# A change to a kernel

A Trainium2 kernel in Tile. Each change is traced through the code before it is run; then its result is given, and at the end why.

## The inputs

From the reference program:

~~~python
D_MODEL = 1024
BATCH = 1
SEQ = 512
DEPTH = 1
GRID_W = 64
NA_HEADS = 16
NA_HEAD_DIM = 64
ATTN_W = NA_HEADS * NA_HEAD_DIM
WIN_R = 8
WIN_C = 16
SSD_EXPAND = 2
D_INNER = SSD_EXPAND * D_MODEL
SSD_HEAD_DIM = 64
SSD_HEADS = D_INNER // SSD_HEAD_DIM
SSD_GROUPS = 8
HEADS_PER_GROUP = SSD_HEADS // SSD_GROUPS
D_STATE = 128
CONV_K = 5
CHUNK = 128
CONV_CH = D_INNER + 2 * SSD_GROUPS * D_STATE
NORM_GROUP = D_INNER // SSD_GROUPS
D_FF = 4 * D_MODEL
N_BRANCH = 2
N_IN = 3 * ATTN_W + D_INNER + CONV_CH + 2 * SSD_HEADS + N_BRANCH * D_MODEL
DN_ALPHA = (2 * DEPTH) ** 0.25
DN_BETA = (8 * DEPTH) ** -0.25
LN_EPS = 1e-5
RMS_EPS = 1e-5
kernel_name = "hybrid_natten_ssd_deepnorm_encoder"
~~~

The reference program's inputs, by name, type and shape:

~~~text
x: float32 [1, 512, 1024]
ln0_g: float32 [1024]
ln0_b: float32 [1024]
w_in: float32 [1, 1024, 11328]
conv_w: float32 [1, 5, 4096]
conv_b: float32 [1, 4096]
a_log: float32 [1, 2, 32]
dt_bias: float32 [1, 2, 32]
d_skip: float32 [1, 32]
ssd_norm_w: float32 [1, 2048]
rpb: float32 [1, 16, 15, 31]
w_attn_br: float32 [1, 1024, 1024]
w_ssd_br: float32 [1, 2048, 1024]
b_gate: float32 [1, 2048]
w_o: float32 [1, 1024, 1024]
ln1_g: float32 [1, 1024]
ln1_b: float32 [1, 1024]
w_ff1: float32 [1, 1024, 4096]
w_ff2: float32 [1, 4096, 1024]
ln2_g: float32 [1, 1024]
ln2_b: float32 [1, 1024]
~~~

## The kernel

This version passes the check below. Parts that the changes do not touch are left out, as marked.

~~~python
from contextlib import ExitStack
import numpy as np
import concourse.bass as bass
import concourse.tile as tile
from concourse import mybir
from concourse._compat import with_exitstack
F32 = mybir.dt.float32
F32R = mybir.dt.float32r
I32 = mybir.dt.int32
AF = mybir.ActivationFunctionType
ALU = mybir.AluOpType
PSUM = bass.MemoryType.PSUM
DRAM = bass.MemoryType.DRAM
P = 128
S = 512
D = 1024
NT = S // P
KD = D // P
D_INNER = 2048
D_FF = 4096
NH = 16
HD = 64
GW = 64
G = 8
HPG = 4
SH = 32
CT = 32
OFF_Q, OFF_K, OFF_V, OFF_Z = 0, 1024, 2048, 3072
OFF_X, OFF_B, OFF_C, OFF_DT, OFF_G = 5120, 7168, 8192, 9216, 9280
ALPHA = 2.0 ** 0.25
EPS = 1e-5
RPB_W = 48
BANKS = {"mm": 2, "tr": 2, "cb": 1, "yd": 1, "so": 2}
PC_CW = 0
PC_CB = PC_CW + CT * 5
PC_BG = PC_CB + CT
PC_NW = PC_BG + 16
# ... lines 38 to 41 left out
PC_N = PC_B1 + KD
CC_ID = 0
CC_TF = 128
CC_TB = 256
CC_MI = 384
CC_M0 = 640
CC_N = 896
@with_exitstack
def encoder_layer(ctx, tc, x, w_in, w_attn_br, w_ssd_br, w_o, w_ff1, w_ff2, pcols, rows64,
                  d_skip, ln_rows, rpb_pad, consts, lmask, out, dbg=None):
    nc = tc.nc
    def dump(name, ap):
        if dbg is not None and name in dbg:
            nc.sync.dma_start(dbg[name], ap)
    cp = ctx.enter_context(tc.tile_pool(name="cp", bufs=1))
    wp = ctx.enter_context(tc.tile_pool(name="wp", bufs=2))
    dp = ctx.enter_context(tc.tile_pool(name="dp", bufs=1, space=DRAM))
    psx = ctx.enter_context(tc.tile_pool(name="psx", bufs=1, space=PSUM))
    def split_weights(parts, nk, ncol, name, hi, lo, eng=nc.vector, pool=None, after=None):
        st = (pool or wp).tile([P, nk, ncol], F32, tag="ws", name=f"ws_{name}")
        c = 0
        for src, r0, c0, n in parts:
# ... lines 64 to 75 left out
    def weights(parts, nk, ncol, name, eng=nc.vector, pool=None, after=None):
        hi = (pool or wp).tile([P, nk, ncol], F32R, tag="wh", name=f"wh_{name}")
        lo = (pool or wp).tile([P, nk, ncol], F32R, tag="wl", name=f"wl_{name}")
        return split_weights(parts, nk, ncol, name, hi, lo, eng, pool, after)
    def mm3(o, lh, ll, rh, rl, start, stop):
        nc.tensor.matmul(o, lh, rh, start=start, stop=False)
        nc.tensor.matmul(o, ll, rh, start=False, stop=False)
        nc.tensor.matmul(o, lh, rl, start=False, stop=stop)
    def rsqrt(pool, v, n, name, keep=None):
        vh = pool.tile([P, n], F32, tag="rs_v", bufs=2, name=f"rs_v_{name}")
        nc.vector.tensor_scalar(out=vh, in0=v, scalar1=EPS, scalar2=None, op0=ALU.add)
        vn = pool.tile([P, n], F32, tag="rs_n", bufs=2, name=f"rs_n_{name}")
        nc.vector.tensor_scalar(out=vn, in0=vh, scalar1=-0.5, scalar2=None, op0=ALU.mult)
        y = pool.tile([P, n], F32, tag="rs_y", bufs=2, name=f"rs_y_{name}") if keep is None else keep
        nc.vector.tensor_scalar(out=y.bitcast(I32), in0=vh.bitcast(I32), scalar1=-0.5,
                                scalar2=float(0x5F3759DF), op0=ALU.mult, op1=ALU.add)
        t = pool.tile([P, n], F32, tag="rs_t", bufs=2, name=f"rs_t_{name}")
        for _ in range(3):
# ... lines 94 to 102 left out
    def layer_norm_core(pool, src, dst, name, keep=None):
        st = pool.tile([P, 2, 6], F32, tag="ln_st", bufs=2, name=f"ln_st_{name}")
        for j in range(2):
            nc.vector.bn_stats(st[:, j, :], src[:, j * 512 : (j + 1) * 512])
        mv, y = keep or (pool.tile([P, 2], F32, tag="ln_mv", bufs=2, name=f"ln_mv_{name}"), None)
        nc.vector.bn_aggr(mv, st)
        r = rsqrt(pool, mv[:, 1:2], 1, name, y)
        nc.vector.tensor_scalar(out=dst, in0=src, scalar1=mv[:, 0:1], scalar2=r, op0=ALU.subtract,
                                op1=ALU.mult)
    hpool = tc.tile_pool(name="hT", bufs=1, reuse_waits="tile")
    xpool = hpool.__enter__()
    hTh = xpool.tile([P, KD, S], F32R, name="hTh")
    hTl = xpool.tile([P, KD, S], F32R, name="hTl")
    ysacc = xpool.tile([P, KD, S], F32, name="ysacc")
    gc = tc.tile_pool(name="gc", bufs=1, reuse_waits="tile")
    gcp = gc.__enter__()
    pa = tc.tile_pool(name="pa", bufs=1, reuse_waits="tile")
    pap = pa.__enter__()
    xts = []
    cst = cp.tile([P, CC_N], F32, name="cst")
    pc = cp.tile([P, PC_N], F32, name="pc")
    for t in range(NT):
        xt = pap.tile([P, D], F32, name=f"xt{t}")
# ... lines 126 to 133 left out
    ones = gcp.tile([P, P], F32, name="ones")
    nc.vector.memset(ones, 1.0)
    eps = cp.tile([P, 1], F32, name="eps")
    nc.vector.memset(eps, EPS)
    warm = cp.tile([P, 1], F32, name="warm")
    nc.scalar.activation(warm, eps, AF.Sqrt)
    def to_channels(xn, t0, nt, gcol, bcol, dsth, dstl, pool, name):
        for k in range(KD):
            tp = psx.tile([P, nt, P], F32, tag="tr", bufs=BANKS["tr"], name=f"tp_{name}_{k}")
            for t in range(nt):
                nc.tensor.transpose(tp[:, t, :], xn[t][:, k * P : (k + 1) * P], ident)
            v = pool.tile([P, nt * P], F32, tag="tc_v", bufs=2, name=f"tc_{name}_{k}")
            nc.scalar.activation(v, tp, AF.Identity, bias=pc[:, bcol + k : bcol + k + 1],
                                 scale=pc[:, gcol + k : gcol + k + 1])
            sl = slice(t0 * P, (t0 + nt) * P)
            nc.vector.tensor_copy(dsth[:, k, sl], v)
            nc.vector.tensor_tensor(out=dstl[:, k, sl], in0=v, in1=dsth[:, k, sl].bitcast(F32),
                                    op=ALU.subtract)
    last = {}
    def in_turn(f, *args, **kw):
        e = f.__self__
        with tc.issue_after(last[e]) if e in last else ExitStack():
            last[e] = f(*args, **kw).ins
    v_, a_ = nc.vector, nc.scalar
    sts = [pap.tile([P, 2, 6], F32, name=f"ln0_st{t}") for t in range(NT)]
    mv = cp.tile([P, NT, 2], F32, name="ln0_mv")
    rs = cp.tile([P, NT, 2], F32, name="ln0_rs")
    ln0 = [(mv[:, t, 0:1], rs[:, t, 0:1]) for t in range(NT)]
    xns = [pap.tile([P, D], F32, name=f"xn{t}") for t in range(NT)]
    dtps = psx.tile([P, S], F32, tag="cb", bufs=BANKS["cb"], name="ps_dt")
    wdt = weights([(w_in, 0, OFF_DT, 64)], KD, 64, "dt", nc.gpsimd, pap)
    banks = (("so", "so", "yd", "tr"), ("tr", "mm", "mm", "so"))
    for t2 in range(2):
        toks = (2 * t2, 2 * t2 + 1)
# ... lines 168 to 173 left out
        vh = pap.tile([P, 2], F32, name=f"ln0_v{t2}")
        in_turn(a_.activation, vh, mv[:, pr, 1], AF.Sqrt, bias=eps)
        nv = pap.tile([P, 2], F32, name=f"ln0_n{t2}")
        in_turn(v_.tensor_scalar, out=nv, in0=mv[:, pr, 1], scalar1=EPS, scalar2=-0.5, op0=ALU.add,
                op1=ALU.mult)
        y = rs[:, pr, 0]
        in_turn(v_.reciprocal, y, vh)
        in_turn(v_.tensor_tensor, out=vh, in0=y, in1=y, op=ALU.mult)
        in_turn(v_.tensor_tensor, out=vh, in0=vh, in1=nv, op=ALU.mult)
        in_turn(v_.scalar_tensor_tensor, out=y, in0=vh, scalar=1.5, in1=y, op0=ALU.add, op1=ALU.mult)
        in_turn(v_.scalar_tensor_tensor, out=rs[:, pr, 1], in0=mv[:, pr, 0], scalar=-1.0, in1=y,
                op0=ALU.mult, op1=ALU.mult)
        halves = (slice(0, 512), slice(512, D))
        for t in toks:
            for c in halves:
                if t % 2 == 0:
                    in_turn(v_.tensor_scalar, out=xns[t][:, c], in0=xts[t][:, c],
                            scalar1=mv[:, t, 0:1], scalar2=rs[:, t, 0:1], op0=ALU.subtract,
                            op1=ALU.mult)
                else:
                    in_turn(a_.activation, xns[t][:, c], xts[t][:, c], AF.Identity,
                            scale=rs[:, t, 0:1], bias=rs[:, t, 1:2])
        tps = [psx.tile([P, 2, 2, P], F32, tag=b, bufs=BANKS[b], name=f"tp_h0_{t2}_{i}")
               for i, b in enumerate(banks[t2])]
# ... lines 198 to 204 left out
        after = []
        for half, tpx in enumerate((tps0, tps)):
            sl = slice(half * 256, (half + 1) * 256)
            for k in range(KD):
                v = pap.tile([P, 2 * P], F32, tag="tc_v", bufs=6, name=f"tc_h0_{half}_{k}")
                ins = nc.scalar.activation(v, tpx[k // 2][:, k % 2], AF.Identity,
                                           bias=pc[:, PC_B0 + k : PC_B0 + k + 1],
                                           scale=pc[:, PC_G0 + k : PC_G0 + k + 1])
                if half and k in (0, 5):
                    after.append(ins.ins)
                eng = nc.gpsimd if k % 2 and half == 0 else nc.vector
                nc.vector.tensor_copy(hTh[:, k, sl], v)
                eng.tensor_tensor(out=hTl[:, k, sl], in0=v, in1=hTh[:, k, sl].bitcast(F32),
                                  op=ALU.subtract)
            for k in range(KD):
                mm3(dtps[:64, sl], wdt[0][:, k, :], wdt[1][:, k, :], hTh[:, k, sl], hTl[:, k, sl],
                    k == 0, k == KD - 1)
    dump("hTh", hTh.bitcast(F32))
    def project(ps, w, col, width=P):
        wh, wl = w
        for k in range(KD):
            mm3(ps, wh[:, k, col : col + width], wl[:, k, col : col + width], hTh[:, k, :],
                hTl[:, k, :], k == 0, k == KD - 1)
    def group_weights(g, after=None, eng=None):
        wb = weights([(w_in, 0, OFF_B + g * P, P), (w_in, 0, OFF_C + g * P, P)], KD, 256, f"bc{g}",
                     nc.gpsimd if eng is None else eng, after=after)
        wx = weights([(w_in, 0, OFF_X + g * 256, 256)], KD, 256, f"x{g}", nc.gpsimd)
        return wb, wx
    w0 = group_weights(0, after, (nc.gpsimd, nc.vector))
    nc.sync.dma_start(cst[:, P:CC_N], consts[:, P:CC_N])
    r64 = gcp.tile([P, 2, 64], F32, name="r64")
    nc.sync.dma_start(r64, rows64.partition_broadcast(P))
    msk = gcp.tile([P, HPG, P], I32, name="msk")
    nc.sync.dma_start(msk, lmask)
    dsk = gcp.tile([P, SH], F32, name="dsk")
    nc.sync.dma_start(dsk, d_skip.partition_broadcast(P))
    pa.__exit__(None, None, None)
    sm = tc.tile_pool(name="sm", bufs=1, side="right", reuse_waits="tile")
    smp = sm.__enter__()
    dtT = smp.tile([64, S], F32, tag="tT", name="dtT")
    nc.scalar.activation(dtT, dtps[:64], AF.Copy)
    tp = psx.tile([P, NT, 64], F32, tag="tr", bufs=BANKS["tr"], name="tp_dt")
    for c in range(NT):
        nc.tensor.transpose(tp[:, c, :], dtT[:, c * P : (c + 1) * P], ident[:64, :64])
    def s64(name):
        return smp.tile([P, NT, 64], F32, name=name)
    xb = s64("xb")
    nc.vector.tensor_tensor(out=xb, in0=tp, in1=r64[:, 0:1, :].to_broadcast([P, NT, 64]), op=ALU.add)
    ab = s64("ab")
    nc.scalar.activation(ab, xb, AF.Abs)
    ee = ab
    ins = nc.scalar.activation(ee, ab, AF.Exp, scale=-1.0)
    rr = s64("rr")
    nc.vector.tensor_scalar(out=rr, in0=ee, scalar1=2.0, scalar2=None, op0=ALU.add)
    nc.vector.reciprocal(rr, rr)
    ss = s64("ss")
# ... lines 261 to 266 left out
    for n in (15, 13, 11, 9, 7, 5, 3):
        nc.vector.scalar_tensor_tensor(out=pp.rearrange(f2), in0=pp.rearrange(f2), scalar=1.0 / n,
                                       in1=uu.rearrange(f2), op0=ALU.add, op1=ALU.mult)
    nc.vector.tensor_scalar(out=ss, in0=ss, scalar1=2.0, scalar2=None, op0=ALU.mult)
    nc.vector.scalar_tensor_tensor(out=pp.rearrange(f2), in0=pp.rearrange(f2), scalar=1.0,
                                   in1=ss.rearrange(f2), op0=ALU.add, op1=ALU.mult)
    dt = gcp.tile([P, NT, 64], F32, name="dt")
    nc.vector.scalar_tensor_tensor(out=dt.rearrange(f2), in0=xb.rearrange(f2), scalar=0.0,
                                   in1=pp.rearrange(f2), op0=ALU.max, op1=ALU.add)
    ea = smp.tile([P, 64], F32, name="ea")
    with tc.issue_after(ins.ins):
        nc.scalar.activation(ea, r64[:, 1, :], AF.Exp)
    nc.vector.tensor_scalar(out=ea, in0=ea, scalar1=-1.0, scalar2=None, op0=ALU.mult)
# ... lines 280 to 286 left out
    er = ab
    nc.scalar.activation(er, ln, AF.Exp, scale=-1.0)
    nc.vector.tensor_tensor(out=er, in0=er, in1=dl, op=ALU.mult)
    nc.vector.scalar_tensor_tensor(out=ln.rearrange(f2), in0=er.rearrange(f2), scalar=-1.0,
                                   in1=ln.rearrange(f2), op0=ALU.add, op1=ALU.add)
    pcs = psx.tile([P, 2, NT, 64], F32, tag="cb", bufs=BANKS["cb"], name="pcs")
    acs_ps = pcs[:, 0, :, :]
# ... lines 294 to 297 left out
    acsT = smp.tile([64, S], F32, tag="tT", name="acsT")
    for d, tri in ((0, tri_f), (1, tri_b)):
        pt = psx.tile([P, S], F32, tag="so", bufs=BANKS["so"], name=f"ps_acsT{d}")
# ... lines 301 to 304 left out
    acs_d = dp.tile([G, NT, 2, HPG, P], F32, name="acs_d")
# ... lines 306 to 308 left out
    amd = gcp.tile([P, NT, 64], F32, name="amd")
    nc.vector.tensor_tensor(out=amd, in0=acs_ps, in1=ln, op=ALU.subtract)
    eacs = gcp.tile([P, NT, 64], F32, name="eacs")
    nc.scalar.activation(eacs, acs_ps, AF.Exp)
    dec = gcp.tile([P, NT, 64], F32, name="dec")
    nc.scalar.activation(dec, tot_ps, AF.Exp)
    wst = gcp.tile([P, NT, 64], F32, name="wst")
    nc.vector.tensor_tensor(out=wst, in0=tot_ps, in1=amd, op=ALU.subtract)
    nc.scalar.activation(wst, wst, AF.Exp)
    sb = tc.tile_pool(name="sb", bufs=1, reuse_waits="tile")
    sbp = sb.__enter__()
    dump("dt", dt)
    dump("eacs", eacs)
    def by_dir(t, c, g):
        return t[:, c, :].rearrange("p (d h) -> p d h", d=2)[:, :, g * HPG : (g + 1) * HPG]
    def conv(ps, ct, name):
        acc = sbp.tile([P, S], F32, tag="cv", bufs=6, name=f"cv_{name}")
        def tap(j):
            return pc[:, PC_CW + ct * 5 + j : PC_CW + ct * 5 + j + 1]
        nc.scalar.activation(acc, ps, AF.Identity, bias=pc[:, PC_CB + ct : PC_CB + ct + 1],
                             scale=tap(2))
        for j in (0, 1, 3, 4):
            d = j - 2
            o = slice(max(0, -d), S - max(0, d))
            i = slice(max(0, d), S - max(0, -d))
            nc.vector.scalar_tensor_tensor(out=acc[:, o], in0=ps[:, i], scalar=tap(j),
                                           in1=acc[:, o], op0=ALU.mult, op1=ALU.add)
        nc.scalar.activation(acc, acc, AF.Silu)
        return acc
    def ssd_project(g, wb, wx):
        res = []
        for i, (w, col, ct) in enumerate(((wb, 0, 16 + g), (wb, P, 24 + g), (wx, 0, 2 * g),
                                          (wx, P, 2 * g + 1))):
            ps = psx.tile([P, S], F32, tag="mm", bufs=BANKS["mm"], name=f"ps_x{g}_{i}")
            project(ps, w, col)
            res.append(conv(ps, ct, f"{g}_{i}"))
        return res
    def z_project(g):
        wz = weights([(w_in, 0, OFF_Z + g * 256, 256)], KD, 256, f"z{g}", nc.gpsimd)
        sz = sbp.tile([P, NT, 256], F32, tag="sz", name=f"sz{g}")
        for c2 in range(2):
            ps = psx.tile([P, 2, 256], F32, tag="mm", bufs=BANKS["mm"], name=f"ps_z{g}_{c2}")
            for j in range(2):
                c = 2 * c2 + j
                for k in range(KD):
                    mm3(ps[:, j, :], hTh[:, k, c * P : (c + 1) * P], hTl[:, k, c * P : (c + 1) * P],
                        wz[0][:, k, :], wz[1][:, k, :], k == 0, k == KD - 1)
            nc.scalar.activation(sz[:, 2 * c2 : 2 * c2 + 2, :], ps, AF.Silu)
        return sz
    def ssd(g, bT, cT, x0, x1):
        xT = (x0, x1)
        tp = psx.tile([P, NT, P], F32, tag="tr", bufs=BANKS["tr"], name=f"tp_b{g}")
        for c in range(NT):
            nc.tensor.transpose(tp[:, c, :], bT[:, c * P : (c + 1) * P], ident)
        btok = sbp.tile([P, NT, P], F32, tag="btok", name=f"btok{g}")
        nc.scalar.activation(btok, tp, AF.Copy)
        xtok = sbp.tile([P, NT, 256], F32, tag="xtok", name=f"xtok{g}")
        for c2 in range(2):
            tp = psx.tile([P, 2, 256], F32, tag="tr", bufs=BANKS["tr"], name=f"tp_x{g}_{c2}")
            for j in range(2):
                for i in range(2):
                    c = 2 * c2 + j
                    nc.tensor.transpose(tp[:, j, i * P : (i + 1) * P],
                                        xT[i][:, c * P : (c + 1) * P], ident)
            nc.scalar.activation(xtok[:, 2 * c2 : 2 * c2 + 2, :], tp, AF.Copy)
        cb = psx.tile([P, NT, P], F32, tag="cb", bufs=BANKS["cb"], name=f"cb{g}")
        for c in range(NT):
            sl = slice(c * P, (c + 1) * P)
            nc.tensor.matmul(cb[:, c, :], bT[:, sl], cT[:, sl], start=True, stop=True)
        cbd = sbp.tile([P, NT], F32, tag="cbd", name=f"cbd{g}")
        junk = sbp.tile([P, P], F32, tag="junk", name=f"junk{g}")
        for c in range(NT):
            nc.vector.tensor_tensor_reduce(out=junk, in0=cb[:, c, :], in1=ident, scale=1.0, scalar=0.0,
                                           op0=ALU.mult, op1=ALU.add, accum_out=cbd[:, c : c + 1])
        coef = sbp.tile([P, NT, HPG], F32, tag="coef", name=f"coef{g}")
        nc.vector.tensor_tensor(out=coef, in0=dt[:, :, 32 + g * HPG : 32 + (g + 1) * HPG],
                                in1=cbd.unsqueeze(2).to_broadcast([P, NT, HPG]), op=ALU.mult)
        nc.vector.tensor_tensor(
            out=coef, in0=coef,
            in1=dsk[:, g * HPG : (g + 1) * HPG].unsqueeze(1).to_broadcast([P, NT, HPG]), op=ALU.add)
        hst = sbp.tile([P, NT, 2, 256], F32, tag="hst", name=f"hst{g}")
        hst8 = hst.rearrange("p c d f -> p (c d) f")
        def of_pairs(t, a, step):
            v = t.rearrange("p c (d h) -> p (c d) h", d=2)[:, :, g * HPG : (g + 1) * HPG]
            return v[:, two(a, step)].unsqueeze(3).to_broadcast([P, 2, HPG, HD])
        def two(a, step):
            e = a + 2 * step
            return slice(a, e if e >= 0 else None, step)
        def weighted(c, ds):
            xw = sbp.tile([P, 2, 256], F32, tag="xw", bufs=2, name=f"xw{g}_{c}")
            x4 = xtok[:, c, :].rearrange("p (h q) -> p h q", h=HPG)
            if len(ds) == 2:
                nc.gpsimd.tensor_tensor(
                    out=xw.rearrange("p d (h q) -> p d h q", h=HPG),
                    in0=x4.unsqueeze(1).to_broadcast([P, 2, HPG, HD]), in1=of_pairs(wst, 2 * c, 1),
                    op=ALU.mult)
            else:
                d = ds[0]
                nc.gpsimd.tensor_tensor(
                    out=xw[:, d, :].rearrange("p (h q) -> p h q", h=HPG), in0=x4,
                    in1=by_dir(wst, c, g)[:, d, :].unsqueeze(2).to_broadcast([P, HPG, HD]),
                    op=ALU.mult)
            return xw
        st = psx.tile([P, 2, 256], F32, tag="so", bufs=BANKS["so"], name=f"st{g}_03")
        for d, c in ((0, 0), (1, 3)):
            xw = weighted(c, (d,))
            nc.tensor.matmul(st[:, d, :], btok[:, c, :], xw[:, d, :], start=True, stop=True)
        nc.scalar.activation(hst8[:, two(2, 3), :], st, AF.Copy)
        xws = {1: weighted(1, (0, 1)), 2: weighted(2, (0, 1))}
        for step, (src, dst) in enumerate((((2, 3), (4, -1)), ((4, -1), (6, -5)))):
            st = psx.tile([P, 2, 256], F32, tag="so", bufs=BANKS["so"], name=f"st{g}_{step}")
            for d in range(2):
                c = (1 + step) if d == 0 else (2 - step)
                nc.tensor.matmul(st[:, d, :], btok[:, c, :], xws[c][:, d, :], start=True, stop=True)
            tmp = sbp.tile([P, 2, 256], F32, tag="htmp", name=f"htmp{g}_{step}")
            nc.gpsimd.tensor_tensor(
                out=tmp.rearrange("p d (h q) -> p d h q", h=HPG),
                in0=hst8[:, two(*src), :].rearrange("p d (h q) -> p d h q", h=HPG),
                in1=of_pairs(dec, *src), op=ALU.mult)
            nc.vector.tensor_tensor(out=hst8[:, two(*dst), :], in0=st, in1=tmp, op=ALU.add)
        y = sbp.tile([P, NT, 256], F32, tag="yz", name=f"yz{g}")
        for c2 in range(2):
            cs = slice(2 * c2, 2 * c2 + 2)
            yd = psx.tile([P, 2, 256], F32, tag="yd", bufs=BANKS["yd"], name=f"yd{g}_{c2}")
            for c in (2 * c2, 2 * c2 + 1):
                bc = sbp.tile([P, 2, HPG, P], F32, tag="bc", bufs=4, name=f"bc{g}_{c}")
                nc.sync.dma_start(bc, acs_d[g, c].partition_broadcast(P))
                for d, eng in ((0, nc.vector), (1, nc.gpsimd)):
                    eng.tensor_tensor(
                        out=bc[:, d], in0=bc[:, d],
                        in1=by_dir(amd, c, g)[:, d, :].unsqueeze(2).to_broadcast([P, HPG, P]),
                        op=ALU.subtract)
                nc.vector.copy_predicated(bc[:, 0], msk, bc[:, 1])
                m = bc[:, 1]
                nc.scalar.activation(m, bc[:, 0], AF.Exp)
                nc.vector.tensor_tensor(out=m, in0=m,
                                        in1=cb[:, c : c + 1, :].to_broadcast([P, HPG, P]),
                                        op=ALU.mult)
                for h in range(HPG):
                    nc.tensor.matmul(yd[:, c % 2, h * HD : (h + 1) * HD], m[:, h, :],
                                     xtok[:, c, h * HD : (h + 1) * HD], start=True, stop=True)
            t2 = sbp.tile([P, 2, 256], F32, tag="t2", bufs=2, name=f"t2_{g}_{c2}")
            nc.gpsimd.tensor_tensor(
                out=t2.rearrange("p c (h q) -> p c h q", h=HPG),
                in0=xtok[:, cs, :].rearrange("p c (h q) -> p c h q", h=HPG),
                in1=coef[:, cs, :].unsqueeze(3).to_broadcast([P, 2, HPG, HD]), op=ALU.mult)
            for c in (2 * c2, 2 * c2 + 1):
                ds = [d for d in range(2) if (c, d) not in ((0, 0), (3, 1))]
                yo = psx.tile([P, 2, 256], F32, tag="so", bufs=BANKS["so"], name=f"yo{g}_{c}")
                d0, d1 = ds[0], ds[-1] + 1
                mm = nc.tensor.matmul(yo[:, d0:d1, :], cT[:, c * P : (c + 1) * P], hst[:, c, d0:d1, :],
                                      start=True, stop=True)
                t1 = sbp.tile([P, 2, 256], F32, tag="t1", bufs=2, name=f"t1_{g}_{c}")
                t14, yo4 = (t[:, d0:d1].rearrange("p d (h q) -> p d h q", h=HPG) for t in (t1, yo))
                if len(ds) == 2:
                    ea4 = of_pairs(eacs, 2 * c, 1)
                else:
                    ea4 = by_dir(eacs, c, g)[:, d0:d1, :].unsqueeze(3).to_broadcast(
                        [P, 1, HPG, HD])
                nc.vector.tensor_tensor(out=t14, in0=yo4, in1=ea4, op=ALU.mult)
                for d in ds:
                    nc.gpsimd.tensor_tensor(out=t2[:, c % 2], in0=t2[:, c % 2], in1=t1[:, d],
                                            op=ALU.add)
            for c in (2 * c2, 2 * c2 + 1):
                nc.vector.tensor_tensor(out=y[:, c, :], in0=yd[:, c % 2], in1=t2[:, c % 2],
                                        op=ALU.add)
        return y, mm.ins
    def gated_norm(g, yz, sz):
        ssq = sbp.tile([P, NT], F32, tag="ssq", name=f"ssq{g}")
        for c in range(NT):
            if c % 2 == 0:
                cs = slice(c, c + 2)
                nc.gpsimd.tensor_tensor(out=yz[:, cs], in0=yz[:, cs], in1=sz[:, cs], op=ALU.mult)
            nc.scalar.activation(sz[:, c, :], yz[:, c, :], AF.Square, accum_out=ssq[:, c : c + 1])
        nc.vector.tensor_scalar(out=ssq, in0=ssq, scalar1=1.0 / 256.0, scalar2=None, op0=ALU.mult)
        r = rsqrt(sbp, ssq, NT, f"rms{g}")
        for c in range(NT):
            nc.vector.tensor_scalar(out=yz[:, c, :], in0=yz[:, c, :], scalar1=r[:, c : c + 1],
                                    scalar2=None, op0=ALU.mult)
        dump(f"yn{g}", yz)
        yTh = sbp.tile([P, 2, S], F32R, tag="yTh", name=f"yTh{g}")
        yTl = sbp.tile([P, 2, S], F32R, tag="yTl", name=f"yTl{g}")
        for i in range(2):
            tp = psx.tile([P, NT, P], F32, tag="tr", bufs=BANKS["tr"], name=f"tp_y{g}_{i}")
            for c in range(NT):
                nc.tensor.transpose(tp[:, c, :], yz[:, c, i * P : (i + 1) * P], ident)
            nw = pc[:, PC_NW + 2 * g + i : PC_NW + 2 * g + i + 1]
            nc.scalar.activation(yTh[:, i, :], tp, AF.Copy, scale=nw)
            nc.vector.scalar_tensor_tensor(out=yTl[:, i, :], in0=tp.rearrange("p c s -> p (c s)"),
                                           scalar=nw, in1=yTh[:, i, :].bitcast(F32), op0=ALU.mult,
                                           op1=ALU.subtract)
        return yTh, yTl
    def ssd_branch(g, yh, yl):
        e = nc.vector if g >= G - 2 else nc.gpsimd
        wh, wl = weights([(w_ssd_br, g * 256, 0, D)], 2, D, f"sbr{g}", e)
        for d in range(KD):
            ps = psx.tile([P, S], F32, tag="mm", bufs=BANKS["mm"], name=f"ps_sbr{g}_{d}")
            for k in range(2):
                mm3(ps, wh[:, k, d * P : (d + 1) * P], wl[:, k, d * P : (d + 1) * P], yh[:, k, :],
                    yl[:, k, :], k == 0, k == 1)
            if g == 0:
                nc.scalar.activation(ysacc[:, d, :], ps, AF.Copy)
            else:
                nc.vector.tensor_tensor(out=ysacc[:, d, :], in0=ps, in1=ysacc[:, d, :], op=ALU.add)
    def merge_gates(d2, br):
        wg = weights([(w_in, 0, OFF_G + br * D + d2 * 256, 256)], KD, 256, f"g{d2}_{br}")
        gt = gep.tile([P, 2, S], F32, tag="gt", bufs=4, name=f"gt{d2}_{br}")
        for j in range(2):
            d = 2 * d2 + j
            ps = psx.tile([P, S], F32, tag="mm", bufs=BANKS["mm"], name=f"ps_g{d}_{br}")
            project(ps, wg, j * P)
            nc.scalar.activation(gt[:, j, :], ps, AF.Sigmoid,
                                 bias=pc[:, PC_BG + br * KD + d : PC_BG + br * KD + d + 1])
        return gt
    nxt = ssd_project(0, *w0)
    for g in range(G):
        y, last_mm = ssd(g, *nxt)
        done = ys if g else None
        ys = gated_norm(g, y, z_project(g))
        if g + 1 < G:
            nxt = ssd_project(g + 1, *group_weights(g + 1))
        if g == 0:
            sm.__exit__(None, None, None)
            ge = tc.tile_pool(name="ge", bufs=1, side="right", reuse_waits="tile")
            gep = ge.__enter__()
            gates = [[merge_gates(0, br) for br in range(2)]]
        if g == G - 1:
            with tc.issue_after(last_mm):
                ssd_branch(g - 1, *done)
        if g != G - 2:
            ssd_branch(g, *ys)
    sb.__exit__(None, None, None)
    gc.__exit__(None, None, None)
    dump("ysacc", ysacc)
    apool = tc.tile_pool(name="ap", bufs=1, reuse_waits="tile")
    app = apool.__enter__()
    aT = app.tile([P, KD, S], F32, tag="aT", name="aT")
    vpool = tc.tile_pool(name="vp", bufs=1, reuse_waits="tile")
    vpp = vpool.__enter__()
    vhl = vpp.tile([P, 4, NH // 2, 4, HD], F32R, name="vhl")
    hb = tc.tile_pool(name="hb", bufs=1, reuse_waits="tile")
    hbp = hb.__enter__()
    hBh = hbp.tile([P, KD, S], F32R, name="hBh")
    hBl = hbp.tile([P, KD, S], F32R, name="hBl")
# ... lines 553 to 557 left out
    for s in range(4):
        wv = weights([(w_in, 0, OFF_V + s * 256, 256)], KD, 256, f"v{s}")
        for b2 in range(2):
            ps = psx.tile([P, 2, 256], F32, tag="mm", bufs=BANKS["mm"], name=f"ps_v{s}_{b2}")
            for j in range(2):
                bs = slice((2 * b2 + j) * P, (2 * b2 + j + 1) * P)
                for k in range(KD):
                    mm3(ps[:, j, :], hBh[:, k, bs], hBl[:, k, bs],
                        wv[0][:, k, :], wv[1][:, k, :], k == 0, k == KD - 1)
            for j in range(2):
                b, prs = 2 * b2 + j, slice(2 * s, 2 * s + 2)
                pv4 = ps[:, j, :].rearrange("p (r h q) -> p r h q", r=2, h=2)
                hi = vhl[:, b, prs, 0:4:3, :]
                nc.scalar.activation(hi, pv4, AF.Copy)
                nc.vector.tensor_tensor(out=vhl[:, b, prs, 1:3, :], in0=pv4, in1=hi.bitcast(F32),
                                        op=ALU.subtract)
    hb.__exit__(None, None, None)
    at = tc.tile_pool(name="at", bufs=1, reuse_waits="tile")
    atp = at.__enter__()
    def q_views(src, dst):
        s3 = src.rearrange("p (r c) -> p r c", r=8)[:, ::-1, :]
        s4 = s3[:, :, 8:56].rearrange("p r (m i) -> p m r i", m=3)
        return ([(s4[:, m, :, ::-1], dst[:, m + 1]) for m in range(3)]
                + [(s3[:, :, 56:64][:, :, ::-1], dst[:, 0, :, 8:16]),
                   (s3[:, :, 0:8][:, :, ::-1], dst[:, 0, :, 0:8])])
    for pr in range(NH // 2):
        wqk = weights([(w_in, 0, OFF_Q + pr * P, P), (w_in, 0, OFF_K + pr * P, P)], KD, 256, f"qk{pr}")
        psq = psx.tile([P, S], F32, tag="mm", bufs=BANKS["mm"], name=f"ps_q{pr}")
        project(psq, wqk, 0)
        qf = atp.tile([P, S], F32, tag="qf", name=f"qf{pr}")
        nc.scalar.activation(qf, psq, AF.Copy, scale=0.125)
        qs = atp.tile([P, 2, 4, 8, 16], F32R, tag="qs", name=f"qs{pr}")
        halves = (slice(0, HD), slice(HD, P))
        for hh, hp in enumerate(halves):
            for sv, dv in q_views(qf[hp], qs[hp, hh]):
                nc.scalar.activation(dv, sv, AF.Copy)
            for (sv, dv), (_, hv) in zip(q_views(qf[hp], qs[halves[1 - hh], hh]),
                                         q_views(qf[hp], qs[hp, hh])):
                nc.gpsimd.tensor_tensor(out=dv, in0=sv, in1=hv.bitcast(F32), op=ALU.subtract)
        psk = psx.tile([P, S], F32, tag="mm", bufs=BANKS["mm"], name=f"ps_k{pr}")
        project(psk, wqk, P)
        kf = atp.tile([P, S], F32, tag="kf", name=f"kf{pr}")
        nc.scalar.activation(kf, psk, AF.Copy)
        kh = atp.tile([P, 2, S], F32R, tag="kh", name=f"kh{pr}")
        kl = atp.tile([P, S], F32R, tag="kl", name=f"kl{pr}")
        for hh, hp in enumerate(halves):
            nc.vector.tensor_copy(kh[hp, hh], kf[hp])
            nc.vector.tensor_copy(kh[halves[1 - hh], hh], kf[hp])
            nc.gpsimd.tensor_tensor(out=kl[hp], in0=kf[hp], in1=kh[hp, hh].bitcast(F32),
                                    op=ALU.subtract)
        kl_g = kl.rearrange("p (r b j) -> p b r j", r=8, b=4)
        for hh in range(2):
# ... lines 610 to 612 left out
            raw = atp.tile([P, 8, 32], F32, tag="raw", bufs=2, name=f"raw{h}")
            base = rpb_pad[h]
            for rr_ in range(8):
                nc.sync.dma_start(
                    raw[rr_ * 16 : (rr_ + 1) * 16],
                    bass.AP(base.tensor, base.offset + rr_ * RPB_W, [[1, 16], [RPB_W, 8], [1, 32]]))
            bias = atp.tile([P, 2, 2, 8, 16], F32, tag="bias", name=f"bias{h}")
            for half in range(2):
                nc.gpsimd.tensor_tensor(
                    out=bias[:, 0, half], in0=raw[:, :, half * 16 : half * 16 + 16],
                    in1=cst[:, CC_MI + half * P : CC_MI + (half + 1) * P].rearrange(
                        "p (r j) -> p r j", r=8), op=ALU.add)
                nc.gpsimd.tensor_tensor(
                    out=bias[:, 1, half], in0=raw[:, :, (1 - half) * 16 : (1 - half) * 16 + 16],
                    in1=cst[:, CC_M0 + half * P : CC_M0 + (half + 1) * P].rearrange(
                        "p (r j) -> p r j", r=8), op=ALU.add)
            sc = atp.tile([P, 4, 256], F32, tag="sc", bufs=2, name=f"sc{h}")
            mx = atp.tile([P, 4], F32, tag="mx", bufs=2, name=f"mx{h}")
            sums = atp.tile([P, 4], F32, tag="sums", bufs=2, name=f"sums{h}")
            for m2 in range(2):
                pss = psx.tile([P, 2, 256], F32, tag="so", bufs=BANKS["so"], name=f"pss{h}_{m2}")
                for j in range(2):
                    m = 2 * m2 + j
                    bsl = slice(m - 1, m + 1) if m else slice(0, 4, 3)
                    nc.tensor.matmul(pss[:, j, :], qs[:, hh, m], kh_g[:, bsl], start=True, stop=False)
                    nc.tensor.matmul(pss[:, j, :], qs[hp, hh, m], kl_g[hp, bsl], start=False,
                                     stop=True)
                for j in range(2):
                    m = 2 * m2 + j
                    nc.vector.tensor_tensor_reduce(
                        out=sc[:, m, :], in0=pss[:, j, :],
                        in1=bias[:, 1 if m == 0 else 0].rearrange("p a r j -> p (a r j)"), scale=1.0,
                        scalar=-3.0e38, op0=ALU.add, op1=ALU.max, accum_out=mx[:, m : m + 1])
            nc.vector.tensor_scalar(out=mx, in0=mx, scalar1=-1.0, scalar2=None, op0=ALU.mult)
            for m in range(4):
                nc.scalar.activation(sc[:, m, :], sc[:, m, :], AF.Exp, bias=mx[:, m : m + 1],
                                     accum_out=sums[:, m : m + 1])
            nc.vector.reciprocal(sums, sums)
# ... lines 651 to 654 left out
            for b2 in range(2):
                tp = psx.tile([P, 2, 2, P], F32, tag="tr", bufs=BANKS["tr"], name=f"tp_p{h}_{b2}")
                for j in range(2):
                    b = 2 * b2 + j
                    for which in range(2):
                        m = (b + which) % 4
                        half = (0 if b == 0 else 1) if m == 0 else 1 - which
                        nc.tensor.transpose(tp[:, j, which, :],
                                            sc[:, m, half * P : (half + 1) * P], ident)
                pth = atp.tile([P, 2, 2, P], F32R, tag="pth", bufs=3, name=f"pth{h}_{b2}")
                ptl = atp.tile([P, 2, 2, P], F32R, tag="ptl", bufs=3, name=f"ptl{h}_{b2}")
                nc.scalar.activation(pth, tp, AF.Copy)
                nc.vector.tensor_tensor(out=ptl, in0=tp, in1=pth.bitcast(F32), op=ALU.subtract)
                pts.append((pth, ptl))
            po = psx.tile([P, 4, P], F32, tag="yd", bufs=BANKS["yd"], name=f"po{h}")
            def pv(b, w0, nw, m0, start, stop):
                th, tl = (t[:, b % 2, w0 : w0 + nw, :] for t in pts[b // 2])
                v = vhl[:, b, pr, 2 * hh : 2 * hh + 2, :]
                nc.tensor.matmul(po[:, m0 : m0 + nw, :], v, th, start=start, stop=False)
                nc.tensor.matmul(po[:, m0 : m0 + nw, :], v, tl, start=False, stop=stop)
# ... lines 675 to 679 left out
            low = atp.tile([P, 4, P], F32, tag="low", name=f"low{h}")
            nc.scalar.activation(low[hp], po[HD - hh * HD : P - hh * HD], AF.Copy)
            pov, lov = (t[hp].rearrange("p m (r i) -> p m r i", r=8) for t in (po, low))
            for (dv, sv), (_, lv) in zip(q_views(aT[hp, pr, :], pov), q_views(aT[hp, pr, :], lov)):
                nc.vector.tensor_tensor(out=dv, in0=sv, in1=lv, op=ALU.add)
    gates.append([merge_gates(1, 0), merge_gates(1, 1)])
    at.__exit__(None, None, None)
    vpool.__exit__(None, None, None)
    dump("aT", aT)
    agp = tc.tile_pool(name="ag", bufs=1, reuse_waits="tile")
    ag = agp.__enter__()
    aTh = ag.tile([P, KD, S], F32R, name="aTh")
    aTl = ag.tile([P, KD, S], F32R, name="aTl")
    for k in range(KD):
        ins = nc.scalar.activation(aTh[:, k], aT[:, k], AF.Copy)
        nc.vector.tensor_tensor(out=aTl[:, k], in0=aT[:, k], in1=aTh[:, k].bitcast(F32),
                                op=ALU.subtract)
    ya = app.tile([P, KD, S], F32, tag="aT", name="ya")
    for d2 in range(4):
        wa = weights([(w_attn_br, 0, d2 * 256, 256)], KD, 256, f"abr{d2}",
                     nc.vector if d2 else nc.gpsimd,
                     after=(ins.ins, ins.ins) if d2 == 1 else None)
        for j in range(2):
            d = 2 * d2 + j
            ps = psx.tile([P, S], F32, tag="mm", bufs=BANKS["mm"], name=f"ps_abr{d}")
            for k in range(KD):
                mm3(ps, wa[0][:, k, j * P : (j + 1) * P], wa[1][:, k, j * P : (j + 1) * P],
                    aTh[:, k, :], aTl[:, k, :], k == 0, k == KD - 1)
            nc.scalar.activation(ya[:, d, :], ps, AF.Copy)
    agp.__exit__(None, None, None)
    rx0 = tc.tile_pool(name="rx0", bufs=1, side="right", reuse_waits="tile")
    rx0p = rx0.__enter__()
    rows0 = rx0p.tile([P, 2, D], F32, name="rows0")
    def first_norm(t, xt, eng):
        nc.sync.dma_start(xt, x[t * P : (t + 1) * P, :])
        mean, rstd = ln0[t]
        eng.tensor_scalar(out=xt, in0=xt, scalar1=mean, scalar2=rstd, op0=ALU.subtract,
                                op1=ALU.mult)
        eng.tensor_tensor(out=xt, in0=xt, in1=rows0[:, 0, :], op=ALU.mult)
        eng.tensor_tensor(out=xt, in0=xt, in1=rows0[:, 1, :], op=ALU.add)
        return xt
    gp = tc.tile_pool(name="gp", bufs=1, side="right", reuse_waits="tile")
    gpp = gp.__enter__()
    mgh = gpp.tile([P, KD, S], F32R, name="mgh")
    mgl = gpp.tile([P, KD, S], F32R, name="mgl")
    for d2 in range(4):
# ... lines 726 to 740 left out
        if d2 == 2:
            h0 = {t: first_norm(t, rx0p.tile([P, D], F32, name=f"xr{t}"), nc.vector)
                  for t in range(2)}
    def row(i):
        r = gep.tile([P, D], F32, tag="gt", bufs=4, name=f"row{i}")
        nc.sync.dma_start(r, ln_rows[i].partition_broadcast(P))
        return r
# ... lines 748 to 751 left out
    fp = ctx.enter_context(tc.tile_pool(name="fp", bufs=1, reuse_waits="tile"))
    h1Th = fp.tile([P, KD, S], F32R, tag="h1Th", name="h1Th")
    h1Tl = fp.tile([P, KD, S], F32R, tag="h1Tl", name="h1Tl")
    acc = [fp.tile([P, D], F32, name=f"acc{t}") for t in range(NT)]
    h0.update({t: first_norm(t, acc[t], nc.gpsimd) for t in (2, 3)})
    ep = tc.tile_pool(name="ep", bufs=1, reuse_waits="tile")
    epp = ep.__enter__()
    def ff1_half(w1, j, ps, half):
        c = slice(half * 256, (half + 1) * 256)
        for k in range(KD):
            mm3(ps[:, c], w1[0][:, k, j * P : (j + 1) * P], w1[1][:, k, j * P : (j + 1) * P],
                h1Th[:, k, c], h1Tl[:, k, c], k == 0, k == KD - 1)
    for t2 in range(2):
        toks = (2 * t2, 2 * t2 + 1)
        for s in range(4):
# ... lines 767 to 769 left out
            pss = {t: psx.tile([P, 256], F32, tag=tag, bufs=BANKS[tag], name=f"ps_o{t}_{s}")
# ... lines 771 to 779 left out
        if t2:
            early = []
            for s in range(2):
                w1 = weights([(w_ff1, 0, s * 256, 256)], KD, 256, f"f1_0_{s}")
                for j in range(2):
                    tag = ("so", "yd", "cb", "so")[2 * s + j]
                    ps = psx.tile([P, S], F32, tag=tag, bufs=BANKS[tag], name=f"ps_f1_0_{2 * s + j}")
# ... lines 787 to 798 left out
    ffp = ctx.enter_context(tc.tile_pool(name="ffp", bufs=1, reuse_waits="tile"))
    NQ = D_FF // D
    for fq in range(NQ):
        last = fq == NQ - 1
        gh = ffp.tile([P, KD, S], F32R, tag="gh", bufs=2, name=f"gh{fq}")
        gl = ffp.tile([P, KD, S], F32R, tag="gl", bufs=2, name=f"gl{fq}")
        for s in range(4):
            if fq or s > 1:
                w1 = weights([(w_ff1, 0, fq * D + s * 256, 256)], KD, 256, f"f1_{fq}_{s}")
            for j in range(2):
# ... lines 809 to 812 left out
                else:
                    ps = psx.tile([P, S], F32, tag="mm", bufs=BANKS["mm"], name=f"ps_f1_{fq}_{f}")
# ... lines 815 to 817 left out
                rl = ffp.tile([P, S], F32, tag="rl", bufs=2, name=f"rl{fq}_{f}")
# ... lines 819 to 821 left out
                nc.vector.tensor_tensor(out=gl[:, f, :], in0=rl, in1=gh[:, f, :].bitcast(F32),
                                        op=ALU.subtract)
        def ff2(ps, t, wh, wl):
            ts_ = slice(t * P, (t + 1) * P)
            for k in range(KD):
                mm3(ps, gh[:, k, ts_], gl[:, k, ts_], wh[:, k, :], wl[:, k, :], k == 0, k == KD - 1)
        if not last:
            for s in range(4):
                w2 = weights([(w_ff2, fq * D, s * 256, 256)], KD, 256, f"f2_{fq}_{s}")
                cs = slice(s * 256, (s + 1) * 256)
                for t in range(NT):
                    ps = psx.tile([P, 256], F32, tag="mm", bufs=BANKS["mm"], name=f"ps_f2_{fq}_{s}_{t}")
# ... lines 834 to 842 left out
    w2h = ffp.tile([P, KD, 512], F32R, tag="gh", bufs=2, name="w2h")
    w2l = ffp.tile([P, KD, 512], F32R, tag="gl", bufs=2, name="w2l")
# ... lines 845 to 850 left out
    for t in range(NT):
        st = ffp.tile([P, 3, 6], F32, tag="ln2_st", bufs=2, name=f"ln2_st{t}")
        for i, (c0, n, wh, wl) in enumerate(slabs):
            ps = psx.tile([P, n], F32, tag="mm", bufs=BANKS["mm"], name=f"ps_f2_3_{t}_{i}")
# ... lines 855 to 858 left out
        mv = ffp.tile([P, 2], F32, tag="ln2_mv", bufs=2, name=f"ln2_mv{t}")
# ... lines 860 to 885 left out
def lay_out(inp):
    def cols(v, n):
        return v.reshape(n, P).T
    a = {k: np.asarray(v) for k, v in inp.items()}
# ... lines 890 to 907 left out
def kernel(**inputs):
    import concourse.bacc as bacc
    from concourse.bass_utils import run_bass_kernel_spmd
    nc = bacc.Bacc("TRN2", target_bir_lowering=False, num_devices=1)
    arrays = {f"in_{k}": v for k, v in lay_out(inputs).items()}
    args = [nc.dram_tensor(k, v.shape, mybir.dt.from_np(v.dtype), kind="ExternalInput").ap()
            for k, v in arrays.items()]
    args.append(nc.dram_tensor("out_0", (S, D), F32, kind="ExternalOutput").ap())
    with tile.TileContext(nc, schedule_with_timeline_sim=True) as tc:
        encoder_layer(tc, *args)
    r = run_bass_kernel_spmd(nc, [arrays], core_ids=[0])
    return r.results[0]["out_0"].reshape(1, S, D)
~~~

## The check

Each version is built for the chip and then run in the instruction-level simulator with its race detector on. The run must end, and the outputs must be finite and agree with the reference within bounds. A version can fail by a data race, a semaphore race, a deadlock, NaN or inf, wrong values, a read of memory that it has not written, or a refusal by the build. The simulator fills memory that was never written with NaN and refuses most reads of bytes that still belong to an earlier tile. Tile gives a tile its slot at its first write; tiles of one tag take their slots in the order in which the code first writes them, while other ready work may be reordered; a deadlock over slots is found when the kernel is built.

## Change 1, to the kernel above

~~~diff
--- before.py
+++ after.py
@@ -322,16 +322,19 @@
     def by_dir(t, c, g):
         return t[:, c, :].rearrange("p (d h) -> p d h", d=2)[:, :, g * HPG : (g + 1) * HPG]
     def conv(ps, ct, name):
+        raw = sbp.tile([P, S], F32, tag="cvr", bufs=3, name=f"cvr_{name}")
         acc = sbp.tile([P, S], F32, tag="cv", bufs=6, name=f"cv_{name}")
         def tap(j):
             return pc[:, PC_CW + ct * 5 + j : PC_CW + ct * 5 + j + 1]
-        nc.scalar.activation(acc, ps, AF.Identity, bias=pc[:, PC_CB + ct : PC_CB + ct + 1],
-                             scale=tap(2))
+        nc.scalar.activation(raw, ps, AF.Copy)
+        nc.vector.tensor_scalar(out=acc, in0=raw, scalar1=tap(2),
+                                scalar2=pc[:, PC_CB + ct : PC_CB + ct + 1], op0=ALU.mult,
+                                op1=ALU.add)
         for j in (0, 1, 3, 4):
             d = j - 2
             o = slice(max(0, -d), S - max(0, d))
             i = slice(max(0, d), S - max(0, -d))
-            nc.vector.scalar_tensor_tensor(out=acc[:, o], in0=ps[:, i], scalar=tap(j),
+            nc.vector.scalar_tensor_tensor(out=acc[:, o], in0=raw[:, i], scalar=tap(j),
                                            in1=acc[:, o], op0=ALU.mult, op1=ALU.add)
         nc.scalar.activation(acc, acc, AF.Silu)
         return acc
@@ -431,7 +434,7 @@
             cs = slice(2 * c2, 2 * c2 + 2)
             yd = psx.tile([P, 2, 256], F32, tag="yd", bufs=BANKS["yd"], name=f"yd{g}_{c2}")
             for c in (2 * c2, 2 * c2 + 1):
-                bc = sbp.tile([P, 2, HPG, P], F32, tag="bc", bufs=4, name=f"bc{g}_{c}")
+                bc = sbp.tile([P, 2, HPG, P], F32, tag="bc", bufs=3, name=f"bc{g}_{c}")
                 nc.sync.dma_start(bc, acs_d[g, c].partition_broadcast(P))
                 for d, eng in ((0, nc.vector), (1, nc.gpsimd)):
                     eng.tensor_tensor(
@@ -486,8 +489,8 @@
             nc.vector.tensor_scalar(out=yz[:, c, :], in0=yz[:, c, :], scalar1=r[:, c : c + 1],
                                     scalar2=None, op0=ALU.mult)
         dump(f"yn{g}", yz)
-        yTh = sbp.tile([P, 2, S], F32R, tag="yTh", name=f"yTh{g}")
-        yTl = sbp.tile([P, 2, S], F32R, tag="yTl", name=f"yTl{g}")
+        yTh = sbp.tile([P, 2, S], F32R, tag=f"yTh{g % 2}", name=f"yTh{g}")
+        yTl = sbp.tile([P, 2, S], F32R, tag=f"yTl{g % 2}", name=f"yTl{g}")
         for i in range(2):
             tp = psx.tile([P, NT, P], F32, tag="tr", bufs=BANKS["tr"], name=f"tp_y{g}_{i}")
             for c in range(NT):
@@ -498,18 +501,24 @@
                                            scalar=nw, in1=yTh[:, i, :].bitcast(F32), op0=ALU.mult,
                                            op1=ALU.subtract)
         return yTh, yTl
-    def ssd_branch(g, yh, yl):
-        e = nc.vector if g >= G - 2 else nc.gpsimd
-        wh, wl = weights([(w_ssd_br, g * 256, 0, D)], 2, D, f"sbr{g}", e)
-        for d in range(KD):
-            ps = psx.tile([P, S], F32, tag="mm", bufs=BANKS["mm"], name=f"ps_sbr{g}_{d}")
-            for k in range(2):
-                mm3(ps, wh[:, k, d * P : (d + 1) * P], wl[:, k, d * P : (d + 1) * P], yh[:, k, :],
-                    yl[:, k, :], k == 0, k == 1)
-            if g == 0:
-                nc.scalar.activation(ysacc[:, d, :], ps, AF.Copy)
-            else:
-                nc.vector.tensor_tensor(out=ysacc[:, d, :], in0=ps, in1=ysacc[:, d, :], op=ALU.add)
+    def ssd_branch(g0, parts):
+        e = nc.vector if g0 + len(parts) == G else nc.gpsimd
+        nk = 2 * len(parts)
+        cols = D * 2 // nk
+        for c0 in range(0, D, cols):
+            wh, wl = weights([(w_ssd_br, g0 * 256, c0, cols)], nk, cols, f"sbr{g0}_{c0}", e)
+            for j in range(cols // P):
+                d = c0 // P + j
+                ps = psx.tile([P, S], F32, tag="mm", bufs=BANKS["mm"], name=f"ps_sbr{g0}_{d}")
+                for k in range(nk):
+                    yh, yl = parts[k // 2]
+                    mm3(ps, wh[:, k, j * P : (j + 1) * P], wl[:, k, j * P : (j + 1) * P],
+                        yh[:, k % 2, :], yl[:, k % 2, :], k == 0, k == nk - 1)
+                if g0 == 0:
+                    nc.scalar.activation(ysacc[:, d, :], ps, AF.Copy)
+                else:
+                    nc.vector.tensor_tensor(out=ysacc[:, d, :], in0=ps, in1=ysacc[:, d, :],
+                                            op=ALU.add)
     def merge_gates(d2, br):
         wg = weights([(w_in, 0, OFF_G + br * D + d2 * 256, 256)], KD, 256, f"g{d2}_{br}")
         gt = gep.tile([P, 2, S], F32, tag="gt", bufs=4, name=f"gt{d2}_{br}")
@@ -521,10 +530,13 @@
                                  bias=pc[:, PC_BG + br * KD + d : PC_BG + br * KD + d + 1])
         return gt
     nxt = ssd_project(0, *w0)
+    ys = []
     for g in range(G):
         y, last_mm = ssd(g, *nxt)
-        done = ys if g else None
-        ys = gated_norm(g, y, z_project(g))
+        if g == G - 1:
+            with tc.issue_after(last_mm):
+                ssd_branch(G - 3, ys[-2:])
+        ys.append(gated_norm(g, y, z_project(g)))
         if g + 1 < G:
             nxt = ssd_project(g + 1, *group_weights(g + 1))
         if g == 0:
@@ -532,11 +544,10 @@
             ge = tc.tile_pool(name="ge", bufs=1, side="right", reuse_waits="tile")
             gep = ge.__enter__()
             gates = [[merge_gates(0, br) for br in range(2)]]
-        if g == G - 1:
-            with tc.issue_after(last_mm):
-                ssd_branch(g - 1, *done)
-        if g != G - 2:
-            ssd_branch(g, *ys)
+        if g in (0, G - 1):
+            ssd_branch(g, ys[-1:])
+        elif g % 2 == 0 and g < G - 2:
+            ssd_branch(g - 1, ys[-2:])
     sb.__exit__(None, None, None)
     gc.__exit__(None, None, None)
     dump("ysacc", ysacc)
~~~

### Trace

1. The diff in order.
 - `conv`: new tile `raw` (tag `cvr`, 3 slots of [128,512] F32). ScalarE copies `ps` into it, VectorE `tensor_scalar` starts `acc`, and the four taps read `raw`, not `ps`.
 - `bc` goes from 4 slots to 3.
 - `yTh`/`yTl` take tags by group parity, so there are four tags of one slot each.
 - `ssd_branch(g0, parts)`: one or two groups contract together, with columns in slabs of `cols`.
 - The loop: `ys` becomes a list, the branch for groups 5 and 6 moves ahead of `gated_norm(7)`, and the call conditions change.

2. `conv` operands. `nc.scalar.activation(raw, ps, AF.Copy)` reads PSUM and writes SBUF, which ScalarE may do. `tensor_scalar` takes two `[P,1]` scalars, `tap(2)` and the bias column of `pc`, both F32. The Trainium skill's VectorE scalar-operand page requires two pointer scalars of one instruction to share a dtype, and they do. The value is raw*tap(2)+bias, as `Identity` with scale and bias gave.

3. Who writes `raw` before the taps? The copy fills all 512 columns. For j=0, d=-2: `o`=2..512, `i`=0..510. For j=4, d=2: `o`=0..510, `i`=2..512. Every read is inside 0..512. `acc` is fully written by `tensor_scalar` before the first tap reads it. The ScalarE-to-VectorE dependency and the VectorE read-after-write pairs are dependencies through tiles, and Tile emits their waits. The two SBUF inputs `raw` and `acc` both start at partition 0, so no differing start quadrant arises.

4. Slots of `cvr` and `cv`. Group 0 makes four convs: `raw` 0, 1, 2 fill the slots, and the fourth waits for the first one's tap j=4. That tap needs only `acc` 0, which has a slot among six. `cv` in group 1: slots 5 and 6 are free, then the third and fourth wait until tiles of group 0 are released, whose readers are in `ssd(0)`, written before `ssd_project(1)`. The `mm` bank is released after the single copy, so nothing waits back on it.

5. `bc` with three slots. A group writes c=0,1,2,3. The c=3 tile waits for the c=0 tile, whose last readers are the four `yd` matmuls of c=0. Those need `m`, `cb` and `xtok`, none of which depends on c=3. `yd` has one bank: c2=1 waits for the `y` adds of c2=0, which need `t2` and `yo` of c 0 and 1. No cycle forms.

6. `ssd_branch` by numbers. One part: nk=2, cols=2048//2=1024, one slab, j=0..7, d=0..7. Two parts: nk=4, cols=2048//4=512, slabs c0=0 and 512, j=0..3, d=0..3 then 4..7. Weight tiles [128,2,1024] and [128,4,512] are both 8192 bytes per partition, like [128,8,256]. For k=0..3, `parts[k // 2]` gives part 0,0,1,1 and `k % 2` gives 0,1,0,1, so row block g0*256+k*128 meets the right half of the right group. How `split_weights` walks the rows is left out, but the call keeps the (source, row, column, count) form used with nk=8. Accumulation starts at k=0 and stops at k=nk-1, one `mm` bank per d, and 512 columns fill exactly one bank.

7. Coverage of groups. g=0: `ssd_branch(0, ys[-1:])`. g=1: none. g=2: (1, groups 1 and 2). g=3: none. g=4: (3, groups 3 and 4). g=5: none. g=6: excluded by `g < G - 2`. g=7, before the append: `ys` holds 0..6, `ys[-2:]` is 5 and 6, with g0=G-3=5. Then (7, group 7). Each group occurs once. `ysacc` is initialised only by g0=0, written first, and the later adds on `ysacc` are tracked dependencies.

8. Could a parity slot be taken before its reader is written? yTh2 takes yTh0's slot after branch 0. yTh3 takes yTh1's after the branch at g=2. yTh4 takes yTh2's, also read there. yTh5 and yTh6 follow the branch at g=4. yTh7 needs yTh5, whose reader is the moved branch, which stands before `gated_norm(7)`. Had that call stayed after it, slot `yTh1` would have closed a loop; the new position prevents it.

9. The `issue_after(last_mm)` edge. It holds the pair branch's PE work behind the last `yo` matmul of `ssd(7)`. `wh` first-write order is bc7, x7, sbr5_0, sbr5_512, z7, sbr7. sbr5 waits on `ssd(7)`, whose inputs are convs already fed by bc7 and x7; `ssd(7)` needs no z7 weight. z7 waits for sbr5 to release. `ssd(7)`'s `yz` slot needs group 6's transposes, independent of group 7. The chain ends.

10. Space with `sb` and `ge` open, in bytes per partition.
 - `cp`: cst 3584, pc 1024 if lines 38 to 41 hold four 8-column blocks, small tiles 128: 4736.
 - `wp`: 6*8192 = 49152.
 - `hT`: 49152.
 - `gc`: 512+512+2048+128+5*1024 = 8320.
 - `ge`: 4*4096 = 16384.
 - `sb`: cvr 6144, cv 12288, sz 4096, btok 2048, xtok 4096, cbd 32, junk 512, coef 64, hst 8192, xw 4096, htmp 2048, yz 4096, bc 12288, t2 4096, t1 4096, ssq 32, yT four tags 16384, rs 256 = 84864.
 - Sum 212608, against about 208 KiB in the Trainium skill's SBUF page, about 212,800: about 200 bytes spare. A fourth `bc` slot would have exceeded it. A further tile in an unprinted line could upset this, but the printed lines fit.

11. Names: `sbr{g0}_{c0}` and `ps_sbr{g0}_{d}` are unique; the attention `raw` lives in another pool under another tag. `e` is VectorE only for g0=7, GpSimd otherwise, and the `ysacc` adds that read PSUM stay on VectorE.

12. Weighing: no fault was followed to a failure. The riskiest new access is the yTh7 write into yTh5's slot, closed by `ssd_branch(G - 3, ys[-2:])` standing before `ys.append(...)`. The narrow point is the about 200 spare bytes, which rest partly on unprinted lines. The forecast is that the version builds and agrees with the reference.

Verdict before the run: it passes the check (chance of passing: 84 in 100).

### Result

The version passed the check.

## Why change 1 passed

A near version deadlocked:

~~~text
DeadlockException: Deadlock detected!
Tile bc7_3_4134 (needed by I-4135, InstDMACopy from kernel.py::438) is waiting for a slot of tag 'bc' of pool 'sb' (bufs=3); all of that tag's slots are held by bc7_0_4085, bc7_1_4096, bc7_2_4123.
Tile yTh6_3855 (needed by I-3862, InstActivation from kernel.py::499) is waiting for a slot of tag 'yTh0' of pool 'sb' (bufs=1); all of that tag's slots are held by yTh4_2971.
Tile tp_b7_4024 (needed by I-4025, InstMatmult from kernel.py::365) is waiting for a slot of tag 'tr' of pool 'psx' (bufs=2); all of that tag's slots are held by tp_y6_0_3857, tp_y6_1_3864.
[cut]
~~~

From that version to this one (the hunks that bear on the fault; one other is left out):

~~~diff
--- before.py
+++ after.py
@@ -529,11 +531,11 @@
         return gt
     nxt = ssd_project(0, *w0)
-    ys = {}
+    ys = []
     for g in range(G):
         y, last_mm = ssd(g, *nxt)
         if g == G - 1:
             with tc.issue_after(last_mm):
-                ssd_branch(G // 2 - 2, (ys[G - 4], ys[G - 3]))
-        ys[g] = gated_norm(g, y, z_project(g))
+                ssd_branch(G - 3, ys[-2:])
+        ys.append(gated_norm(g, y, z_project(g)))
         if g + 1 < G:
             nxt = ssd_project(g + 1, *group_weights(g + 1))
@@ -543,6 +545,8 @@
             gep = ge.__enter__()
             gates = [[merge_gates(0, br) for br in range(2)]]
-        if g % 2 and g != G - 3:
-            ssd_branch(g // 2, (ys[g - 1], ys[g]))
+        if g in (0, G - 1):
+            ssd_branch(g, ys[-1:])
+        elif g % 2 == 0 and g < G - 2:
+            ssd_branch(g - 1, ys[-2:])
     sb.__exit__(None, None, None)
     gc.__exit__(None, None, None)
~~~

The place most likely to break is `yTh6`, written in `gated_norm(6)` before `ssd(7)`, into the `yTh0` slot that `yTh4` held. Here the `elif g % 2 == 0 and g < G - 2:` call at g=4 runs `ssd_branch(3, ...)` on groups 3 and 4, so `yTh4`'s reader waits for nothing in `ssd(7)`.

The near version paired groups 4 and 5 and deferred them to `ssd_branch(G // 2 - 2, (ys[G - 4], ys[G - 3]))` under `tc.issue_after(last_mm)` at g=7. Its message pins the cycle. `yTh6_3855` waits for `yTh4_2971`, and `yTh4` is freed only by that branch, held behind `ssd(7)`'s last `yo` matmul. `ssd(7)` cannot begin its transposes because `tp_b7_4024` needs a `tr` bank, both held by `tp_y6_0_3857` and `tp_y6_1_3864`. Those banks are emptied by the writes into `yTh6` and `yTl6`. The `bc7_3_4134` line is likely a consequence, since `ssd(7)` stands still.

The deferred call now holds groups 5 and 6. Group 5's slot is next wanted by `yTh7`, written after `ssd(7)`, and group 6's by nothing. The deciding rule, from the code and message: a tile's reader must not wait for work that needs the slot's next tenant.

On a chip. No chip run of this version is shown, and a pass in the simulator leaves that open.

The trace in hindsight. The forecast was right. Step 8 decided it: "yTh5 and yTh6 follow the branch at g=4" rules out the cycle that the near version met.

Step 8 is false where it says "Had that call stayed after it, slot `yTh1` would have closed a loop". `yTh7` would wait for the branch, and the branch for `ssd(7)`, which needs no `yTh7`. The kernel before the change has that order: one `yTh` slot, with `ssd_branch(g - 1, *done)` after `gated_norm`, and it passes. Step 12 therefore credits the position before `ys.append(...)` wrongly; the g=4 call protects the critical slot.

The total of 212608 bytes recounts correctly, resting in part on the left-out lines 38 to 41. The pass settles the space doubt.

To carry over. When a branch is deferred behind a later group's matmul, find the next writer of each slot it reads; that writer must not stand before the matmul while holding PSUM banks the matmul's inputs need.
